# A change to a kernel

A Trainium2 kernel in raw Bass. Each change is traced through the code before it is run; then its result is given, and at the end why.

## The inputs

From the reference program:

~~~python
D_MODEL = 1024
BATCH = 1
SEQ = 512
DEPTH = 1
DEC_BATCH = 8
DEC_SEQ = 1
PAST_LEN = 1024
PAGE_SIZE = 128
HEAD_DIM = 64
POOL_WINDOWS = (2, 4, 8, 16)
POOL_WIDTH = D_MODEL // 4
POOL_GROUP = POOL_WIDTH // len(POOL_WINDOWS)
POOL_STATE = max(POOL_WINDOWS) - 1
NSA_WIDTH = D_MODEL // 2
NSA_HEADS = NSA_WIDTH // HEAD_DIM
NSA_KV_HEADS = 2
NSA_REP = NSA_HEADS // NSA_KV_HEADS
N_BRANCH = 3
CMP_BLOCK = 32
CMP_STRIDE = 16
CMP_HIDDEN = 2 * HEAD_DIM
SEL_BLOCK = 64
SEL_TOPK = 16
CMP_PER_SEL = SEL_BLOCK // CMP_STRIDE
WINDOW = 512
FORCE_BONUS = 1000.0
MEM_LEN = 256
MEM_WIDTH = D_MODEL - POOL_WIDTH - NSA_WIDTH
MEM_HEADS = 4
MEM_HEAD_DIM = MEM_WIDTH // MEM_HEADS
ROPE_DIM = HEAD_DIM // 4
ROPE_THETA = 500000.0
N_EXPERT_GROUPS = 4
EXPERTS_PER_GROUP = 8
TOP_K_INNER = 2
EXPERT_FF = 512
Q_BLOCK = 128
N_KV_SLOTS = 4
NSA_KV_WIDTH = N_BRANCH * 2 * NSA_KV_HEADS * HEAD_DIM
GATE_WIDTH = NSA_HEADS * N_BRANCH
EPS = 1e-6
~~~

The reference program's inputs, by name, type and shape:

~~~text
x_prompt: float32 [1, 512, 1024]
x_sample: float32 [8, 1, 1024]
cache_kv: float32 [1, 80, 128, 4, 2, 64]
cache_win: float32 [1, 8, 512, 2, 2, 64]
state_pool: float32 [1, 8, 15, 256]
cache_mem_kv: float32 [1, 8, 256, 2, 4, 64]
page_table: int32 [8, 8]
mem_prompt: float32 [1, 256, 1024]
g_attn: float32 [1, 1024]
w_in: float32 [1, 1024, 1816]
g_q: float32 [1, 64]
g_k: float32 [1, 3, 64]
pe_cmp: float32 [1, 2, 32, 64]
w_cmp1: float32 [1, 2, 2048, 128]
w_cmp2: float32 [1, 2, 128, 64]
w_pool: float32 [1, 4, 64, 64]
s_pool: float32 [1, 256]
g_mem: float32 [1, 1024]
w_mem_kv: float32 [1, 1024, 512]
g_mq: float32 [1, 64]
g_mk: float32 [1, 64]
g_mix: float32 [1, 1024]
w_out: float32 [1, 1024, 1024]
g_ffn: float32 [1, 1024]
w_router1: float32 [1, 1024, 4]
b_router1: float32 [1, 4]
w_router2: float32 [1, 1024, 4, 8]
b_router2: float32 [1, 4, 8]
w_gate: float32 [1, 4, 8, 1024, 512]
w_up: float32 [1, 4, 8, 1024, 512]
w_down: float32 [1, 4, 8, 512, 1024]
~~~

## The kernel

This version passes the check below. Parts that the changes do not touch are left out, as marked.

~~~python
from contextlib import ExitStack
import concourse.bass as bass
from concourse import mybir
F32 = mybir.dt.float32
BF16 = mybir.dt.bfloat16
I32 = mybir.dt.int32
U32 = mybir.dt.uint32
ALU = mybir.AluOpType
ACT = mybir.ActivationFunctionType
AX = mybir.AxisListType
P = 128
D = 1024
KD = D // P
T = 512
NB = 8
PAST = 1024
PAGE = 128
HD = 64
R, G = 4, 2
H = R * G
MEM = 256
MH = 4
EPS = 1e-6
SCALE = HD ** -0.5
# ... lines 25 to 27 left out
TILES = T // P
# ... lines 29 to 33 left out
ORDER = [0, 1, NB] + list(range(2, NB))
HALVES = [(s, hf) for s in ORDER for hf in range(2 if s < NB else 1)]
KP = ORDER.index(NB)
U0, Q0, K0, M0, V0, G0 = 0, 256, 768, 1152, 1408, 1792
ZW = 1816
ZC = ZW // 4
NG = (V0 - Q0) // HD
FRONT = 2 * ZW + 2 * KD * P + 3 * (V0 - Q0) + HD * MH + 4 * N_ITEMS + 4 * D
# ... lines 42 to 44 left out
CAP = 64
# ... lines 46 to 49 left out
UNIT = KD * FF
HALF = UNIT // 2
RING = 11
PARTS = 4 * KD * CAP + 2 * FF + D
C_ID = 0
C_CAUS = C_ID + P
C_CADD = C_CAUS + P
# ... lines 57 to 72 left out
C_SLOT = C_LAST + 1
CW = C_SLOT + CAP
# ... lines 75 to 82 left out
def constants():
    import numpy as np
    c = np.zeros((P, CW), np.float32)
    i = np.arange(P)
    c[:, C_ID:C_ID + P] = np.eye(P)
    c[:, C_CAUS:C_CAUS + P] = np.where(i[None, :] <= i[:, None], 0.0, NEG)
# ... lines 89 to 99 left out
    for w, win in enumerate(WINDOWS):
# ... lines 101 to 103 left out
        before = ((tout + P - tin < win) & (tout + P - tin > 0)) / np.float32(win)
        first = ((tin <= tout) & (tout - tin < win)) / np.minimum(tout + 1, win).astype(np.float32) - eye
        for j, m in enumerate((own, before, first)):
# ... lines 107 to 126 left out
    turn, at = rank // 16, rank % 16
    c[:, C_SLOT + 32 * (turn // 2) + turn % 2 + 2 * np.where(turn % 2 == 0, at, 15 - at)] = rank
# ... lines 129 to 137 left out
    def then(self, ins):
        self.n += 1
        ins.then_inc(self.sem, 1)
        self.eng.wait_ge(self.sem, self.n)
class Kernel:
    def __init__(self, nc, ins, outs):
        self.nc, self.ins, self.outs = nc, ins, outs
        self.stack = ExitStack()
        self.n_sems, self.stage_sems = 0, []
    def sb(self, name, shape, dt=F32, stack=None):
        return (stack or self.stack).enter_context(self.nc.sbuf_tensor(name, shape, dt))
    def sem(self, name, stack):
        self.n_sems += 1
        s = self.nc.alloc_semaphore(f"{name}_{self.n_sems}")
        if stack is not self.stack:
            self.stage_sems.append(s)
        return s
    def close(self, stage):
        stage.close()
        self.nc.clear_and_free_semaphores(self.stage_sems)
        self.nc.all_engine_barrier()
        self.stage_sems = []
    def c(self, at, n, rows=P):
        return self.consts[0:rows, at:at + n]
    def front_parts(self, sizes):
        parts, at = [], 0
        for n in sizes:
            parts.append(self.front[:, at:at + n])
            at += n
        return parts
    def project(self):
        nc, I, O = self.nc, self.ins, self.outs
        st = ExitStack()
        first, sample = 2, 2 + TILES
# ... lines 172 to 199 stand in the diff
            return memz[:, t, :] if t < first else z[:, t - first, :]
        def groups(t):
            return (0, MH) if t < first else (Q0, NG)
        chunks = [1, 1] + [4] * (TILES + 1)
        self.z_chunks = sum(chunks)
        done = lambda t: sum(chunks[:t])
        def in_psum(t, a):
            if t < first:
# ... lines 208 to 226 stand in the diff
            sp.wait_ge(stored, 32)
            sp.dma_start(self.pages[:, :], I["page_table"]).then_inc(self.pages_in, 16)
            sp.wait_ge(self.pages_in, 16)
            sp.wait_ge(z_in_psum, 2)
            for i in range(2):
                self.load_half(sp, i)
            sp.dma_start(self.w1[:, :, :, :], I["w_cmp1"].rearrange("q (l p) n -> p q l n", p=P)).then_inc(self.w1_in, 16)
            sp.dma_start(self.pe_pos[:, :, :], I["pe"]).then_inc(self.w1_in, 16)
            for i in range(2, 4):
                self.load_half(sp, i)
            k3 = lambda t, r: z[0:r, t, K0:K0 + 384].rearrange("p (b c) -> p b c", b=3)
            v3 = lambda t, r: z[0:r, t, V0:V0 + 384].rearrange("p (b c) -> p b c", b=3)
            for t in range(5):
                r = ROWS[t]
                sp.wait_ge(z_done, first + t + 1)
                if t < TILES:
                    kv, win, at = O["kv_p"], O["win_p"], t * P
                else:
                    kv, win, at = O["kv_s"], None, 0
                dst = kv[at:at + r, :].rearrange("p (b s c) -> p b s c", b=2, s=2)
                sp.dma_start(dst[:, :, 0, :], k3(t, r)[:, 0:2, :]).then_inc(stored, 16)
                sp.dma_start(dst[:, :, 1, :], v3(t, r)[:, 0:2, :]).then_inc(stored, 16)
                if t < TILES:
                    sp.dma_start(win[at:at + r, 0:128], k3(t, r)[:, 2, :]).then_inc(stored, 16)
                    sp.dma_start(win[at:at + r, 128:256], v3(t, r)[:, 2, :]).then_inc(stored, 16)
                else:
                    dst = O["win_s"].rearrange("(b n) c -> b n c", b=NB)[:, T - 1, :]
                    sp.dma_start(dst[:, 0:128], k3(t, r)[:, 2, :]).then_inc(stored, 16)
                    sp.dma_start(dst[:, 128:256], v3(t, r)[:, 2, :]).then_inc(stored, 16)
                    sp.dma_start(O["pool_s"].rearrange("(b n) c -> b n c", b=NB)[:, STATE - 1, :],
                                 z[0:NB, t, U0:U0 + 256]).then_inc(stored, 16)
            sp.dma_start(O["pool_p"], z[P - STATE:P, TILES - 1, U0:U0 + 256]).then_inc(stored, 16)
        def gpsimd(pool):
            pool.wait_ge(win_in, 64)
            src = I["cache_win"].rearrange("(b n) c -> b (n c)", b=NB)
            dst = O["win_s"].rearrange("(b n) c -> b (n c)", b=NB)
            w = (T - 1) * 256
            pool.dma_start(dst[:, 0:w].rearrange("b (a n) -> b a n", a=7), src[:, 256:256 + w].rearrange("b (a n) -> b a n", a=7)).then_inc(self.moved, 16)
            src = I["state_pool"].rearrange("(b n) c -> b (n c)", b=NB)
            dst = O["pool_s"].rearrange("(b n) c -> b (n c)", b=NB)
            pool.dma_start(dst[:, 0:(STATE - 1) * 256], src[:, 256:STATE * 256]).then_inc(self.moved, 16)
# ... lines 268 to 286 stand in the diff
                w = n * HD
                buf = zt(t)[0:r, at:at + w]
                b3 = buf.rearrange("p (n d) -> p n d", d=HD)
                if t == 0:
                    dve.wait_ge(head_in, 16)
                dve.wait_ge(sq_ready, t + 1)
                ch.then(nc.vector.tensor_reduce(gstat[0:r, t, 0:n], junk[0:r, t % 2, 0:w].rearrange("p (n d) -> p n d", d=HD), AX.X, ALU.add))
                nc.vector.tensor_scalar(gstat[0:r, t, 0:n], gstat[0:r, t, 0:n], 1.0 / HD, EPS, ALU.mult, ALU.add).then_inc(gms_ready, 1)
                dve.wait_ge(grms_ready, t + 1)
                ch.then(nc.vector.reciprocal(gstat[0:r, t, 0:n], gstat[0:r, t, 0:n]))
                ch.then(nc.vector.tensor_tensor(b3, b3, gstat[0:r, t, 0:n].unsqueeze(2).broadcast_to([r, n, HD]), ALU.mult))
                last = nc.vector.tensor_tensor(buf, buf, g_head[0:r, V0 - Q0:V0 - Q0 + w] if t < first else g_head[0:r, 0:w], ALU.mult)
                if t < first:
                    last.then_inc(z_done, 1)
                    return
                ch.then(last)
                h3 = zt(t)[0:r, Q0:M0].rearrange("p (n d) -> p n d", d=HD)
                x1, x2 = h3[:, :, 0:8], h3[:, :, 8:16]
                cos = self.c(C_COS + 8 * (t - first), 8, r).unsqueeze(1).broadcast_to([r, 14, 8])
                sin = self.c(C_SIN + 8 * (t - first), 8, r).unsqueeze(1).broadcast_to([r, 14, 8])
                if t == first:
                    dve.wait_ge(consts_in, 16)
                rot = junk[0:r, t % 2, 0:448].rearrange("p (j n d) -> p j n d", j=4, d=8)
                for j, (a, b) in enumerate(((x1, cos), (x2, sin), (x2, cos), (x1, sin))):
                    last = nc.vector.tensor_tensor(rot[:, j, :, :], a, b, ALU.mult)
# ... lines 312 to 324 stand in the diff
            def roots(t):
# ... lines 326 to 363 stand in the diff
                    pe.wait_ge(z_ready, a + 1)
                if t > first:
                    pe.wait_ge(z_ready, done(t - 1) + a + 1)
            def product(t, a, k):
                r = rows[t]
                rhs = w_in[k][:, a * ZC:(a + 1) * ZC] if t >= first else w_mem[:, k, :]
# ... lines 370 to 384 stand in the diff
                        if t == first and k % 2 == 0:
# ... lines 386 to 391 stand in the diff
                        for k in range(KD):
                            product(t, a, k)
        st.close()
        return sync, gpsimd, vector, scalar, tensor
    def load_half(self, sp, i):
        s, hf = HALVES[i]
        dst = self.raw[:, i % 4, :, :, :]
        if s == NB:
            for c in range(2):
                sp.dma_start(dst[:, c, :, 0:256], self.outs["kv_p"][256 * c:256 * c + 256, 0:256].rearrange("(p t) c -> p t c", t=2)).then_inc(self.kv_in[i % 4], 16)
            return
        src = self.ins["cache_kv"].rearrange("(g p t) c -> g p (t c)", p=64, t=2)
        for pg in range(4):
            at = sp.value_load(self.pages[0:1, bass.ds(s * NB + 4 * hf + pg, 1)], min_val=0, max_val=src.shape[0] - 1)
            half = slice(64 * (pg % 2), 64 * (pg % 2) + 64)
            sp.dma_start(dst[half, pg // 2, :, :].rearrange("p t c -> p (t c)"),
                         src[bass.ds(at, 1), :, :].rearrange("g p c -> (g p) c")).then_inc(self.kv_in[i % 4], 16)
    def half_in(self, eng, i):
        eng.wait_ge(self.kv_in[i % 4], sum(32 if HALVES[j][0] == NB else 64 for j in range(i % 4, i + 1, 4)))
    def stream(self):
        nc, I, O = self.nc, self.ins, self.outs
        st = ExitStack()
        S = lambda n: self.sem(n, st)
        raw, w1 = self.raw, self.w1
        kvc = self.xg.rearrange("p u (c a t d) -> p u c a t d", c=2, a=4, t=2)
        NG3 = 3 * G * NC_S
        xk, KsT, KwT, KmT, gxk, _, xv, gxv, _, Q, Qm, w2, w2pad, imp, scb, sst, kTn, gat, g64, hbias, zb, _, winK, memK = self.front_parts(
            (3072, 1024, 512, 512, NG3, 182, 3072, NG3, 290, NB * 72, 2 * NB * 36, 128, 256, 96, 64, 16, 16, 24, 3, 2, 256, 35, 1024, 1024))
        XT = [a.rearrange("p (s g r m) -> p s g r m", s=3, g=G, r=8) for a in (xk, xv)]
        gx = [gxk, gxv]
        gt = self.os_buf[:, 0:2 * NG3].rearrange("p (q n) -> p q n", q=2)
# ... lines 423 to 431 left out
        Vs = self.w_b[:, 0:8192].rearrange("p (b c t d) -> p b c t d", b=NB, c=4, t=2)
        Vw = self.w_b[:, 8192:12288].rearrange("p (b c d) -> p b c d", b=NB, c=4)
        wk_in, mk_in = ([S(f"{n}_in{j}") for j in range(2)] for n in ("wk", "mk"))
        v_in, w_in_, zeroed, steps_d, vs_ready, xt_cleared, pe_ready = (S(n) for n in (
            "v_in", "cmp_w_in", "zeroed", "stream_dve", "vs_ready", "xt_cleared", "pe_ready"))
        small_in_psum, q_ready, turned, out_a, out_d, sorted_ = (S(n) for n in (
            "small_in_psum", "q_ready", "turned", "out_a", "out_d", "sorted"))
        hid_in_psum, hx_ready, he_ready, gel_ready, kc_in_psum, vc_in_psum, kc_ready, vc_ready = (S(n) for n in (
            "hid_in_psum", "hx_ready", "he_ready", "gel_ready", "kc_in_psum", "vc_in_psum", "kc_ready", "vc_ready"))
        gate_out, gate_in, gclamp, gexp, gsig = (S(n) for n in ("gate_out", "gate_in", "gclamp", "gexp", "gsig"))
        scored, cs_in_psum, ec, pc, imp_in_psum, es, ps_ready, pT_in_psum, pT_ready, o_in_psum, oT_ready, os_in_psum = (S(n) for n in (
# ... lines 443 to 448 left out
        first = {s: sum(units[r] for r in ORDER[:j]) for j, s in enumerate(ORDER)}
# ... lines 450 to 453 left out
        def after_half(i):
            s, hf = HALVES[i]
            return first[s] + (2 if s == NB else 5 + hf)
# ... lines 457 to 460 left out
        late = self.w_a[:, 2048:6144]
        Vm = [self.w_a[:, at:at + 2048].rearrange("p (b j d) -> p b j d", b=4, j=2) for at in (6144, 0)]
        ssb, swb, smb = late[0:64, 0:1040], late[0:64, 1040:1568], late[0:32, 2400:2656]
        pTw = late[:, 1568:1824].rearrange("p (a b) -> p a b", a=4)
        pTm = late[:, 1824:1888].rearrange("p (a b) -> p a b", a=2)
        pTs = late[:, 1888:2400].rearrange("p (a b) -> p a b", a=8)
        dgn = late[0:64, 2656:2784].rearrange("p (a b) -> p a b", a=2)
        nw = late[0:NB, 2784:2912].rearrange("p (a b) -> p a b", a=2)
        oa, om = late[:, 2912:3168], late[:, 3168:3680]
        pTc = late[0:64, 3680:3744]
        zb2 = late[0:1, 3744:4000].bitcast(BF16)
        marks = {}
        def vector(dve):
            ch = Chain(dve, steps_d)
            def out(s):
                for u in range(1, units[s], 2):
                    dve.wait_ge(turned, first[s] + u + 1)
                    if u < 4:
                        dst = XT[u % 2][:, slot_of[s], :, :, 32 * (u // 2):32 * (u // 2) + 32]
                        src = ps[:, 5, :].rearrange("p (g m r) -> p g r m", g=G, r=8)
                    else:
                        dst = KsT[:, 512:1024] if u == 5 else KmT[:, :, :].rearrange("p a n -> p (a n)")
                        src = ps[:, 5, :]
                    nc.vector.tensor_copy(dst, src).then_inc(out_d, 1)
# ... lines 485 to 502 left out
            dve.wait_ge(self.heads_done, N_ITEMS)
# ... lines 504 to 512 left out
            for g in range(G):
# ... lines 514 to 516 left out
                for hp in range(2):
                    h = 2 * hp + g
                    ins = nc.vector.tensor_copy(Qm[half, hp, :].rearrange("p (b x) -> p b x", x=36)[:, :, h:h + 1],
                                                cmp_[half, 32 + 8 * hp:40 + 8 * hp].unsqueeze(2))
# ... lines 521 to 523 left out
            nc.vector.reciprocal(gat[:, :], gat[:, :]).then_inc(gsig, 1)
# ... lines 525 to 528 left out
            def weights(j, rows, probs, gate, mark):
                ch.then(nc.vector.reciprocal(sst[0:rows, j, 3:4], sst[0:rows, j, 2:3]))
# ... lines 531 to 563 left out
            ch.then(nc.vector.tensor_scalar(dgn[:, 1, :], self.c(C_ID, 64, 64), swb[:, 512:513], None, ALU.mult))
# ... lines 565 to 578 left out
            for par in range(2):
                out4 = ssb[:, 0:1024].rearrange("p (c t k j) -> p c t k j", c=4, t=2, k=4)
                in4 = sel0[0:64, :, :].rearrange("p a (c t k j) -> p (a c) t k j", c=2, t=2, k=4)
                mask = imp[:, 2, :].rearrange("p (c k) -> p c k", c=4).unsqueeze(3).broadcast_to([64, 4, 4, 32])
# ... lines 583 to 586 left out
            nc.vector.tensor_copy(late[:, 1568:1824], ps[:, 5, 0:256])
            nc.vector.tensor_copy(pTc[0:NC_S, :], ps[0:NC_S, 5, 256:320])
            nc.vector.tensor_copy(late[:, 1824:1888], ps[:, 5, 448:512])
# ... lines 590 to 592 left out
            ch.then(nc.vector.tensor_scalar(dgn[:, 0, :], self.c(C_ID, 64, 64), ssb[:, 1024:1025], None, ALU.mult))
            marks["sp"] = ch.n
            dve.wait_ge(pT_in_psum, 2)
            nc.vector.tensor_copy(late[:, 1888:2400], ps[:, 4, :])
# ... lines 597 to 603 left out
        def sync(sp):
            sp.wait_ge(self.turned_x, N_ITEMS)
            sp.dma_start(w2[:, :, :], I["w_cmp2"].rearrange("q p n -> p q n")).then_inc(w_in_, 16)
            for i in range(4, len(HALVES)):
                half_free(sp, i - 4)
                if HALVES[i][0] == NB:
                    sp.wait_ge(self.stored, 16 * (2 + 4 * TILES + 5 + 1))
                self.load_half(sp, i)
            srcw = I["cache_win"].rearrange("(b p j) c -> b p j c", b=NB, j=4)
            srcm = I["cache_mem"].rearrange("(b p j) c -> b p j c", b=NB, j=2)
# ... lines 614 to 619 left out
        def gpsimd(pool):
            pool.wait_ge(self.turned_x, N_ITEMS)
# ... lines 622 to 627 left out
            def sort(i):
                s, hf = HALVES[i]
                self.half_in(pool, i)
                if i >= 2:
                    r, h = HALVES[i - 2]
                    pool.wait_ge(turned, first[r] + 2 * h + 2)
                else:
                    pool.wait_ge(self.norm_done, N_ITEMS)
# ... lines 636 to 638 left out
                if s < NB:
                    if i == 0:
                        pool.wait_ge(self.z_made, self.z_chunks)
# ... lines 642 to 645 left out
            pool.wait_ge(self.heads_done, N_ITEMS)
# ... lines 647 to 665 left out
        def scalar(act):
            srcw = I["cache_win"].rearrange("(b p j) c -> b p j c", b=NB, j=4)
            srcm = I["cache_mem"].rearrange("(b p j) c -> b p j c", b=NB, j=2)
# ... lines 669 to 673 left out
            def out(s):
                for u in range(0, units[s], 2):
                    act.wait_ge(turned, first[s] + u + 1)
                    if u < 4:
                        dst = XT[u % 2][:, slot_of[s], :, :, 32 * (u // 2):32 * (u // 2) + 32]
                        src = ps[:, 4, :].rearrange("p (g m r) -> p g r m", g=G, r=8)
                    else:
                        dst, src = KsT[:, 0:512] if u == 4 else KwT[:, :], ps[:, 4, :]
                    nc.scalar.copy(dst, src).then_inc(out_a, 1)
                if s + 2 < NB:
                    act.wait_ge(turned, first[s] + 8)
                    load(s + 2)
            def tanh(j, q):
                act.wait_ge(hx_ready, 2 * j + q + 1)
                nc.scalar.activation(gt[:, q, :], gt[:, q, :], ACT.Tanh, scale=0.7978845608028654).then_inc(he_ready, 1)
            out(0)
            act.wait_ge(gclamp, 1)
            nc.scalar.activation(gat[:, :], gat[:, :], ACT.Exp, scale=-1.0).then_inc(gexp, 1)
# ... lines 692 to 702 left out
            nc.scalar.activation(smb[:, :], smb[:, :], ACT.Exp, bias=sst[0:32, 1, 1:2], scale=SCALE,
                                 accum_out=sst[0:32, 1, 2:3]).then_inc(es, 1)
            act.wait_ge(steps_d, marks["wmax"])
            nc.scalar.activation(swb[:, 1:513], swb[:, 1:513], ACT.Exp, bias=sst[:, 2, 1:2], scale=SCALE,
# ... lines 707 to 709 left out
            nc.scalar.activation(scb[:, 0:NC_S], scb[:, 0:NC_S], ACT.Exp, bias=sst[:, 0, 1:2], scale=SCALE,
                                 accum_out=sst[:, 0, 2:3]).then_inc(es, 1)
            act.wait_ge(steps_d, marks["smax"])
            nc.scalar.activation(ssb[:, 0:1025], ssb[:, 0:1025], ACT.Exp, bias=sst[:, 3, 1:2], scale=SCALE,
                                 accum_out=sst[:, 3, 2:3]).then_inc(es, 1)
        def tensor(pe):
            ident = lambda n, at=0: self.consts[at:at + n, C_ID + at:C_ID + at + n]
            def turn(s, u):
                n = first[s] + u
                if n >= 2:
                    pe.wait_ge(out_d if n % 2 else out_a, n // 2)
                dst = ps[:, 4 + n % 2, :]
                if u < 4:
                    i = half_of[s, u // 2]
                    pe.wait_ge(sorted_, i + 1)
                    for c in range(4):
                        src = kvc[:, i % 2, c % 2, 2 * (u % 2) + c // 2, :, :].rearrange("p t d -> p (t d)")
                        ins = nc.tensor.transpose(dst[:, 128 * c:128 * c + 128], src, ident(P))
                elif u < 6:
                    i = half_of[s, u - 4]
                    for c in range(4):
                        ins = nc.tensor.transpose(dst[:, 128 * c:128 * c + 128], raw[:, i % 4, c // 2, c % 2, 256:384], ident(P))
                elif u == 6:
                    pe.wait_ge(wk_in[s % 2], 16 * (s // 2 + 1))
                    for c in range(4):
                        ins = nc.tensor.transpose(dst[:, 128 * c:128 * c + 128], winK[:, s % 2, c, :], ident(P))
                else:
                    pe.wait_ge(mk_in[s % 2], 16 * (s // 2 + 1))
                    for c in range(4):
                        ins = nc.tensor.transpose(dst[:, 128 * c:128 * c + 128], memK[:, s % 2, c % 2, 128 * (c // 2):128 * (c // 2) + 128], ident(P))
                ins.then_inc(turned, 1)
            def small():
                for r in range(R):
                    nc.tensor.transpose(cmp_[:, 8 * r:8 * r + 8], z[0:NB, smp, Q0 + 128 * r:Q0 + 128 * r + 128], ident(NB))
# ... lines 744 to 748 left out
            def compress(j, q, taps):
                if taps[0] == 0:
                    last = ORDER[3 * j + 2]
                    upto = first[last] + min(4, units[last])
# ... lines 753 to 766 left out
            def score(s, part):
                q = Q[:, 64 * s:64 * s + 64]
                if part == 0:
                    if s == 0:
                        pe.wait_ge(q_ready, 1)
                    pe.wait_ge(out_a, (first[s] + 8) // 2)
                    pe.wait_ge(out_d, (first[s] + 8) // 2)
                    nc.tensor.matmul(sel0[0:64, 0, :], q, KsT[:, 0:512], **add)
                    nc.tensor.matmul(win0[64:128, :], q, KwT[:, :], **add)
                elif part == 1:
                    nc.tensor.matmul(sel0[0:64, 1, :], q, KsT[:, 512:1024], **add)
                elif part == 2:
# ... lines 779 to 795 left out
            for j, s in enumerate(ORDER):
# ... lines 797 to 806 left out
                if j == 0:
                    pe.wait_ge(zeroed, 6)
                    pe.wait_ge(self.z_kept, self.z_chunks)
                    for a in range(4):
                        nc.tensor.matmul(ps[:, a, :], zb[0:1, 0:128], zb[0:1, :], start=True, stop=False, skip_group_check=True)
                    pe.wait_ge(self.heads_done, N_ITEMS)
# ... lines 813 to 907 left out
        (area, mT, mz, mkT, rms, state, w_pool, cols, w_router, gate, stt, sq, xin) = self.front_parts(
            (4 * D, KD * NTOK, 1024, 512, 256, 256, 128, 10, KD * 36, TILES * 24, 6 * 32, 8, 2 * D))
# ... lines 910 to 930 left out
    def load_mix(self, sp):
        I = self.ins
        sp.dma_start(self.w_pool, I["w_pool"].rearrange("(a p) d -> p a d", a=2)).then_inc(self.mix_consts_in, 16)
        sp.dma_start(self.state[0:NB * STATE, :], I["state_pool"]).then_inc(self.mix_consts_in, 16)
        with self.nc.allow_non_contiguous_dma("1280 gains"):
            for a, n, src in ((KD, 2, 2 * D), (0, KD, 0)):
                sp.dma_start(self.cols[:, a:a + n], I["mix_rows"][src:src + n * P].rearrange("(k p) -> p k", p=P)).then_inc(self.cols_in, 16)
        for i in range(2):
            sp.dma_start(self.rows4[i], I["x"][OUT_ORDER[i] * P:OUT_ORDER[i] * P + P, :]).then_inc(self.x4_in[i], 16)
        sp.dma_start(self.rows_g, I["mix_rows"][D:].partition_broadcast(P)).then_inc(self.wout_in, 16)
        for j in range(2):
            sp.dma_start(self.w_out[:, 4 * j:4 * j + 4, :], I["w_out"].rearrange("(k p) n -> p k n", k=KD)[:, 4 * j:4 * j + 4, :]).then_inc(self.wout_in, 16)
        sp.dma_start(self.w_router, I["w_router"].rearrange("(p k) n -> p k n", k=KD)).then_inc(self.wout_in, 16)
    def attend(self):
        nc, I, O = self.nc, self.ins, self.outs
        st = ExitStack()
        S = lambda n: self.sem(n, st)
# ... lines 948 to 968 left out
        (squared, ssq_in_psum, ms_ready, root_ready, normed) = (S(n) for n in (
            "squared", "ssq_in_psum", "ms_ready", "root_ready", "normed"))
# ... lines 971 to 1015 left out
        def sync(sp):
            sp.dma_start(self.bands, I["bands"]).then_inc(self.bands_in, 16)
# ... lines 1018 to 1038 left out
        def tensor(pe):
# ... lines 1040 to 1075 left out
            def turn(v):
                t, kind, k = values[v]
                w = (t + 1) * P
                for j in (1, 0):
                    pe.wait_ge(weighed_d if j else weighed, need[v] + 1)
                    if v >= 1:
                        pe.wait_ge(pT_d if j else pT_a, v)
                    for c in range(4):
                        if kind == "cmp":
                            ins = nc.tensor.transpose(ps[0:NC_P, 4 + j, 128 * c:128 * c + 128], probC[:, t % 2, j, 32 * c:32 * c + NC_P], ident)
                        elif kind == "mem":
                            ins = nc.tensor.transpose(ps[:, 4 + j, 128 * c:128 * c + 128], probM[:, t % 2, j, 128 * c:128 * c + 128], ident)
                        else:
                            ins = nc.tensor.transpose(ps[:, 4 + j, 128 * c:128 * c + 128], probS[:, int(kind == "win"), j, w * c + 128 * k:w * c + 128 * k + 128], ident)
                    ins.then_inc(p_turned_d if j else p_turned, 1)
            def value(v):
# ... lines 1092 to 1094 left out
                if kind == "cmp":
                    if t == 0:
                        pe.wait_ge(ms_ready, 1)
# ... lines 1098 to 1100 left out
                if kind == "mem":
# ... lines 1102 to 1104 left out
                    else:
                        pe.wait_ge(ms_ready, t + 2)
# ... lines 1107 to 1163 left out
            def ssq(a):
                pe.wait_ge(squared, a + 1)
                if a >= 1:
                    pe.wait_ge(ms_ready, a + 1)
# ... lines 1168 to 1199 left out
        def vector(dve):
# ... lines 1201 to 1240 left out
            def factor(u):
# ... lines 1242 to 1253 left out
                if kind == "mem":
                    nc.vector.reciprocal(f, total).then_inc(factors, 1)
# ... lines 1256 to 1264 left out
                else:
                    nc.vector.tensor_tensor(pr, pr, f[:, n:2 * n].unsqueeze(2).broadcast_to([P, n, w]), ALU.mult).then_inc(weighed_d, 1)
            def pool_ms():
                dve.wait_ge(ssq_in_psum, 1)
                nc.vector.tensor_scalar(rows_p, ps[:, 6, :], 1.0 / 256, EPS, ALU.mult, ALU.add).then_inc(ms_ready, 1)
# ... lines 1270 to 1280 left out
            def ms(a):
# ... lines 1282 to 1290 left out
                ins.then_inc(ms_ready, 1)
            def scale(a):
# ... lines 1293 to 1334 left out
        def scalar(act):
            act.wait_ge(gclamp, 1)
            nc.scalar.activation(gate[:, :, :], gate[:, :, :], ACT.Exp, scale=-1.0).then_inc(gexp, 1)
            for n in range(0, len(pre), 2):
                act.wait_ge(turned, n + 1)
                nc.scalar.activation(pre[n][1], ps[:, 4, :], ACT.Copy, scale=-SCALE if n in queries else 1.0).then_inc(out_a, 1)
            def exp(u):
# ... lines 1342 to 1350 left out
                else:
                    n = shape(u)[0]
                    for i in range(2 * n):
                        ins = nc.scalar.activation(pr[:, i // n, i % n, :], sc[:, i // n, i % n, :], ACT.Exp, bias=stt[:, u % 6, 0, i:i + 1],
                                                   scale=-1.0, accum_out=stt[:, u % 6, 2, i:i + 1])
# ... lines 1356 to 1363 left out
            def take(v):
# ... lines 1365 to 1369 left out
                nc.scalar.copy(pT[0:rows, v % 2, 0, :], ps[0:rows, 4, :]).then_inc(pT_a, 1)
            def out(t):
                act.wait_ge(valued, end_of[t] + 1)
                nc.scalar.copy(mT[:, 2:6, t * P:t * P + P], ps[:, 6, :].rearrange("p (k n) -> p k n", k=4))
                nc.scalar.copy(mT[:, 6:8, t * P:t * P + P], ps[:, 7, 0:256].rearrange("p (k n) -> p k n", k=2)).then_inc(o_out, 1)
            def root(a):
                act.wait_ge(ms_ready, a + 2)
                nc.scalar.activation(rms_of[a], rms_of[a], ACT.Sqrt).then_inc(root_ready, 1)
# ... lines 1378 to 1381 left out
            nc.scalar.copy(rT[:, 0, 0:T], ps[:, 6, :]).then_inc(rT_a, 1)
            act.wait_ge(self.cols_in, 32)
            for a in range(2):
                act.wait_ge(y_in_psum, a + 1)
                nc.scalar.activation(mT[:, a, 0:T], ps[:, 6 + a, :], ACT.Copy, scale=cols[:, KD + a:KD + a + 1]).then_inc(y_out, 1)
                nc.scalar.activation(sqT[:, 4 * a:4 * a + 4, :].rearrange("p k n -> p (k n)"), ps[:, 6 + a, :], ACT.Square, scale=cols[:, KD + a:KD + a + 1]).then_inc(y_squared, 1)
            for v in range(NV):
# ... lines 1389 to 1401 left out
                if v == 8:
                    act.wait_ge(ms_ready, 1)
# ... lines 1404 to 1410 left out
    def mix(self):
        nc, I, O = self.nc, self.ins, self.outs
        st = ExitStack()
        S = lambda n: self.sem(n, st)
# ... lines 1415 to 1417 left out
        wout_in, x_in = self.wout_in, self.x4_in
# ... lines 1419 to 1433 left out
        stored = [S(f"h_stored{j}") for j in range(2)]
# ... lines 1435 to 1440 left out
        def sync(sp):
            sp.wait_ge(valued, NV)
            for i in range(2, NT):
                t = OUT_ORDER[i]
                sp.dma_start(xin[i][0:ROWS[t], :], I["x"][t * P:t * P + ROWS[t], :]).then_inc(x_in[i], 16)
            between = [(6, 7), (0, 1), (2,), (10,), (3,)]
            for i, t in enumerate(OUT_ORDER):
# ... lines 1448 to 1450 left out
                if i == 3:
                    sp.wait_ge(stored[1], 32)
# ... lines 1453 to 1457 left out
                sp.dma_start(self.hn_dram[t * P:t * P + r, :], hn[0:r, i % 2, :]).then_inc(stored[i % 2], 16)
                sp.dma_start(O["y"][t * P:t * P + r, :], h[i][0:r, :]).then_inc(stored[i % 2], 16)
            for u in (4, 9):
                self.load_unit(sp, u)
            sp.wait_ge(stored[0], 32 * ((NT + 1) // 2))
            sp.wait_ge(stored[1], 32 * (NT // 2))
# ... lines 1464 to 1467 left out
        def gpsimd(pool):
# ... lines 1469 to 1472 left out
            pool.wait_ge(stored[0], 32 * ((NT + 1) // 2))
            pool.wait_ge(stored[1], 32 * (NT // 2))
# ... lines 1475 to 1477 left out
        def tensor(pe, last_ssq):
# ... lines 1479 to 1548 left out
            for hot, bank, done in ((hot_tok, 0, table_in_psum), (hot_w, 1, w_table_in_psum)):
# ... lines 1550 to 1557 left out
                ins.then_inc(done, 1)
            stay_awake(4)
        def scalar(act):
            def route(i):
# ... lines 1562 to 1565 left out
                nc.scalar.copy(hT[:, i % 2, :, 0:r], ps[:, 4:6, :].rearrange("p a (k t) -> p (a k) t", t=P)[:, :, 0:r]).then_inc(hT_ready, 1)
# ... lines 1567 to 1580 left out
        def vector(dve, late_scales):
# ... lines 1582 to 1592 left out
            def norm_h(i):
# ... lines 1594 to 1596 left out
                dve.wait_ge(x_in[i], 16)
                if i >= 2:
                    dve.wait_ge(stored[i % 2], 32 * (i // 2))
                if t < TILES:
                    nc.vector.tensor_tensor(h[i][0:r, :].rearrange("p (a n) -> p a n", a=2), ps[0:r, b:b + 2, :],
                                            xin[i][0:r, :].rearrange("p (a n) -> p a n", a=2), ALU.add).then_inc(h_read, 1)
                else:
                    dve.wait_ge(h_copied, 1)
                    nc.vector.tensor_tensor(h[i][0:r, :], spread[0:r, :], xin[i][0:r, :], ALU.add).then_inc(h_read, 1)
                dve.wait_ge(h_read, i + 1)
                ch.then(nc.vector.tensor_tensor_reduce(hn[0:r, i % 2, :], h[i][0:r, :], h[i][0:r, :], 1.0, 0.0, ALU.mult, ALU.add, sq[0:r, 2:3]))
                nc.vector.tensor_scalar(sq[0:r, 0:1], sq[0:r, 2:3], 1.0 / D, EPS, ALU.mult, ALU.add).then_inc(hms, 1)
# ... lines 1609 to 1611 left out
            def weigh_last():
                i, rows = NT - 1, hn[:, (NT - 1) % 2, :]
                dve.wait_ge(x_in[i], 16)
                dve.wait_ge(stored[i % 2], 32 * (i // 2))
# ... lines 1616 to 1622 left out
                nc.vector.tensor_scalar(sq[:, 0:1], sq[:, 2:3], 1.0 / D, EPS, ALU.mult, ALU.add).then_inc(hms, 1)
# ... lines 1624 to 1672 left out
            nc.vector.tensor_tensor(slot_hot, rank.unsqueeze(2).broadcast_to([P, 2 * NT, CAP]),
                                    self.c(C_SLOT, CAP).unsqueeze(1).broadcast_to([P, 2 * NT, CAP]), ALU.is_equal).then_inc(hot_ready, 1)
# ... lines 1675 to 1680 left out
            nc.vector.tensor_tensor(hot_w, one, each(pw.unsqueeze(3)), ALU.mult).then_inc(hot_w_ready, 1)
# ... lines 1682 to 1733 left out
    def load_unit(self, sp, u, parts=(0, 1)):
# ... lines 1735 to 1747 left out
    def experts(self):
        nc, I, O = self.nc, self.ins, self.outs
        st = ExitStack()
        S = lambda n: self.sem(n, st)
        ps, xg, xg_in, unit_in = self.ps, self.xg, self.xg_in, self.unit_in
        FH = FF // 2
        _, _, xT, gc, hh, yb = self.front_parts((UNIT, UNIT, 4 * KD * CAP, 2 * FH, 2 * FH, D))
        hT = self.c(C_CAUS, KF * CAP)
        xT = xT.rearrange("p (j k s) -> p j k s", j=2, k=KD)
        gc, hh, yb = (a.rearrange("p (j n) -> p j n", j=2) for a in (gc, hh, yb))
        hT = hT.rearrange("p (k s) -> p k s", k=KF // 2)
        (x_turned, xT_ready, gate_done, up_done, ge_ready, hh_ready, h_turned, hT_ready, y_in_psum, y_copied, y_out, steps) = (
            S(n) for n in ("x_turned", "xTe_ready", "gate_done", "up_done", "ge_ready", "hh_ready",
                           "h_turned", "hTe_ready", "ye_in_psum", "y_copied", "y_out", "experts_dve"))
        rows = O["y"].rearrange("n (a d) -> (n a) d", a=2)
# ... lines 1763 to 1782 left out
        def sync(sp):
# ... lines 1784 to 1791 left out
            with needed(sp):
# ... lines 1793 to 1795 left out
                with sp.Fori(0, NOVER) as j:
# ... lines 1797 to 1800 left out
                    sp.dma_start(self.w_a[:, 2 * UNIT:3 * UNIT].rearrange("p (h j d) -> p h j d", h=2, d=D), vd[bass.ds(e, 1), :, :, :, :].rearrange("e p h j d -> (e p) h j d")).then_inc(o_w_in, 16)
# ... lines 1802 to 1828 left out
        def tensor(pe):
            def turn(out, rows, chunks):
                m, w = rows.shape
                ident = self.consts[0:m, C_ID:C_ID + m]
                for k in range(chunks):
                    dst, src = ps[:, out, m * k:m * k + m], rows[:, k:w:chunks]
                    if k == 0:
                        ins = nc.tensor.matmul(dst, src, ident, start=True, stop=True)
                    else:
                        ins = nc.tensor.transpose(dst, src, ident)
                return ins
            def arrived(u, half):
                pe.wait_ge(unit_in[half][u % RING], 16 * (u // RING + 1))
            def gate_up(n):
                pe.wait_ge(xT_ready, n // 2 * 2 + 2)
                slot = n % 2
                for m, bank, done in ((0, slot, gate_done), (1, 2 + slot, up_done)):
                    w = [self.gate_or_up(3 * n + m, j) for j in range(2)]
                    for k in range(KD):
                        if k % 4 == 0:
                            arrived(3 * n + m, k // 4)
                        for h in range(2):
                            ins = nc.tensor.matmul(ps[h * CAP:h * CAP + CAP, bank, 0:FH], xT[:, n // 2 % 2, k, CAP * slot:CAP * slot + CAP], w[k // 4][:, k % 4, h * FH:h * FH + FH],
                                                   start=(k == 0), stop=(k == KD - 1))
                            if k == KD - 1:
                                ins.then_inc(done, 1)
                        if k == KD // 2 - 1:
                            ins.then_inc(first_half, 1)
            def turn_x(p, half):
                if half == 0:
                    pe.wait_ge(xg_in[p % 2], 16 * (p // 2 + 1))
                if 2 * p + half >= 1:
                    pe.wait_ge(xT_ready, 2 * p + half)
# ... lines 1862 to 1880 left out
            def turn_h(n):
                pe.wait_ge(hh_ready, n + 1)
                turn(5, hh[:, n % 2, :], KF // 2).then_inc(h_turned, 1)
# ... lines 1884 to 1893 left out
            with needed(pe):
# ... lines 1895 to 1902 left out
                with pe.Fori(0, NOVER) as j:
                    pe.wait_ge(o_xg_in, j * 16 + 16)
                    turn(4, xg[0:CAP, 0, :], KD).then_inc(o_x_turned, 1)
# ... lines 1906 to 1914 left out
                    turn(5, hh[:, 0, :], KF // 2).then_inc(o_h_turned, 1)
# ... lines 1916 to 1922 left out
        def vector(dve):
            ch = Chain(dve, steps)
            def take_x(p, half):
                dve.wait_ge(x_turned, 2 * p + half + 1)
                nc.vector.tensor_copy(xT[:, p % 2, 4 * half:4 * half + 4, :].rearrange("p k s -> p (k s)"), ps[:, 4, :]).then_inc(xT_ready, 1)
# ... lines 1928 to 2003 left out
        def scalar(act):
            def tanh(n):
# ... lines 2006 to 2008 left out
                nc.scalar.activation(gc[:, n % 2, :], ps[0:2 * CAP, n % 2, 0:FH], ACT.Tanh, scale=0.5).then_inc(ge_ready, 1)
            def take_y(n):
# ... lines 2011 to 2013 left out
                nc.scalar.activation(yb[:, n % 2, :], ps[0:2 * CAP, 6 + n % 2, :], ACT.Copy, scale=self.slot_w[:, n:n + 1]).then_inc(y_copied, 1)
# ... lines 2015 to 2019 left out
            with needed(act):
                act.wait_ge(y_out, 16 * NEXP)
                with act.Fori(0, NOVER) as j:
                    act.wait_ge(o_gate_up, j + 1)
                    nc.scalar.activation(gc[:, 0, :], ps[:, 0, 0:FH], ACT.Tanh, scale=0.5).then_inc(o_ge, 1)
                    act.wait_ge(o_y_psum, j + 1)
                    nc.scalar.activation(yb[:, 0, :], ps[:, 6, :], ACT.Copy, scale=self.slot_w[:, bass.ds(j + NEXP, 1)]).then_inc(o_y_ready, 1)
        return st, (sync, gpsimd, vector, scalar, tensor)
    def run(self):
        nc = self.nc
        sb = self.sb
        with self.stack:
# ... lines 2032 to 2035 left out
            self.w_b = sb("w_b", [P, 3 * KD * FF])
# ... lines 2037 to 2047 left out
            self.consts = sb("consts", [P, CW])
# ... lines 2049 to 2065 left out
            late = 2 * UNIT + PARTS
# ... lines 2067 to 2071 left out
def kernel(**inputs):
# ... lines 2073 to 2085 left out
    arrays = {
# ... lines 2087 to 2092 left out
        "g_head": np.concatenate([np.tile(f["g_q"][0], H), np.repeat(f["g_k"][0][:, None], G, 1).reshape(-1),
# ... lines 2094 to 2114 left out
    ins = {k: nc.dram_tensor(f"in_{k}", v.shape, mybir.dt.from_np(v.dtype), kind="ExternalInput").ap() for k, v in arrays.items()}
    outs = {k: nc.dram_tensor(f"out_{k}", s, F32, kind="ExternalOutput").ap() for k, s in shapes.items()}
# ... lines 2117 to 2124 left out
~~~

## The check

Each version is built for the chip and then run in the instruction-level simulator with its race detector on. The run must end, and the outputs must be finite and agree with the reference within bounds. A version can fail by a data race, a semaphore race, a deadlock, NaN or inf, wrong values, a read of memory that it has not written, or a refusal by the build. The simulator fills memory that was never written with NaN and refuses most reads of bytes that still belong to an earlier tile.

## Change 1, to the kernel above

~~~diff
--- before.py
+++ after.py
@@ -172,28 +172,30 @@
         n_items = sample + 1
         rows = [P, P] + ROWS
         early = self.w_b[:, 0:6 * ZW].rearrange("p (k n) -> p k n", n=ZW)
-        late, xT, junk, g_head, stat, xn, g_rows = self.front_parts(
-            (2 * ZW, 2 * KD * P, 2 * (V0 - Q0), V0 - Q0 + HD * MH, n_items * 4, 2 * D, 2 * D))
+        late, xT, junk, g_head, stat, g_cols, scratch, xbuf = self.front_parts(
+            (2 * ZW, 2 * KD * P, 2 * (V0 - Q0), V0 - Q0 + HD * MH, n_items * 4, 2 * KD, D, 3 * D - 2 * KD))
         late = late.rearrange("p (k n) -> p k n", n=ZW)
         xT = xT.rearrange("p (j k n) -> p j k n", j=2, k=KD)
-        junk, xn, g_rows = (a.rearrange("p (j n) -> p j n", j=2) for a in (junk, xn, g_rows))
+        junk = junk.rearrange("p (j n) -> p j n", j=2)
+        g_cols = g_cols.rearrange("p (j k) -> p j k", j=2)
         stat = stat.rearrange("p (t n) -> p t n", n=4)
         w_in = [early[:, k, :] for k in range(6)] + [late[:, k, :] for k in range(KD - 6)]
         w_mem = self.raw[:, 2:4, :, :, :].rearrange("p s a b c -> p (s a b) c")
         xin2 = self.xg
-        xin = [xin2[:, 0, :], xin2[:, 1, :], self.w_b[:, 6 * ZW:6 * ZW + D]]
+        xin = [xin2[:, 0, :], xin2[:, 1, :], self.w_b[:, 6 * ZW:6 * ZW + D], xbuf[:, 0:D], xbuf[:, D:2 * D]]
         gstat = self.w_b[:, 6 * ZW + D:6 * ZW + D + n_items * NG].rearrange("p (t n) -> p t n", n=NG)
         S = lambda n: self.sem(n, st)
-        consts_in, gains_in, head_in, win_in, wmem_in = S("consts_in"), S("gains_in"), S("head_in"), S("win_in"), S("wmem_in")
-        x_in = [S(f"x_in{j}") for j in range(3)]
+        ident_in, consts_in, gains_in, head_in = S("ident_in"), S("consts_in"), S("gains_in"), S("head_in")
+        win_in, wmem_in = S("win_in"), [S(f"wmem_in{j}") for j in range(2)]
+        x_in = [S(f"x_in{j}") for j in range(len(xin))]
         dve_step = S("dve_step")
-        xn_ready, xT_in_psum, xT_ready, z_in_psum, z_ready = (S(n) for n in (
-            "xn_ready", "xT_in_psum", "xT_ready", "z_in_psum", "z_ready"))
+        rstd_ready, row_scaled, xT_in_psum, xT_ready, z_in_psum, z_ready = (S(n) for n in (
+            "rstd_ready", "row_scaled", "xT_in_psum", "xT_ready", "z_in_psum", "z_ready"))
         ms_ready, rms_ready, sq_ready, gms_ready, grms_ready, z_done, stored = (S(n) for n in (
             "ms_ready", "rms_ready", "sq_ready", "gms_ready", "grms_ready", "z_done", "stored"))
         pz, pt = self.pz, self.pt
         z = self.z
-        self.norm_done, self.turned_x, self.z_made, self.z_kept, self.heads_done, self.stored = xn_ready, xT_in_psum, z_in_psum, z_ready, z_done, stored
+        self.norm_done, self.turned_x, self.z_made, self.z_kept, self.heads_done, self.stored = ms_ready, xT_in_psum, z_in_psum, z_ready, z_done, stored
         memz = self.raw[:, 0, 0, :, :]
         xs = [I["mem"][j * P:(j + 1) * P, :] for j in range(2)] + [I["x"][t * P:t * P + ROWS[t], :] for t in range(5)]
         def zt(t):
@@ -208,19 +210,25 @@
                 return pz[:, t, :]
             return pz[:, a, 0:ZC] if t < sample else pz[32 * a:32 * a + NB, a, 0:ZC]
         def sync(sp):
-            sp.dma_start(xin[0][0:rows[0], :], xs[0]).then_inc(x_in[0], 16)
-            sp.dma_start(self.consts[:, :], I["consts"]).then_inc(consts_in, 16)
-            sp.dma_start(g_rows[:, :, :], I["g_rows"].partition_broadcast(P)).then_inc(gains_in, 16)
-            sp.dma_start(w_mem[:, :, :], I["w_mem"].rearrange("(p k) n -> p k n", k=KD)).then_inc(wmem_in, 16)
-            sp.dma_start(xin[1][0:rows[1], :], xs[1]).then_inc(x_in[1], 16)
+            def load_x(t):
+                sp.dma_start(xin[t % len(xin)][0:rows[t], :], xs[t]).then_inc(x_in[t % len(xin)], 16)
+            load_x(0)
+            sp.dma_start(self.consts[:, C_ID:C_ID + P], I["consts"][:, C_ID:C_ID + P]).then_inc(ident_in, 16)
+            for j in range(2):
+                sp.dma_start(w_mem[:, 4 * j:4 * j + 4, :], I["w_mem"].rearrange("(p k) n -> p k n", k=KD)[:, 4 * j:4 * j + 4, :]).then_inc(wmem_in[j], 16)
+                load_x(j + 1)
             for j in range(4):
                 sp.dma_start(early[:, 2 * j:2 * j + 2, :] if j < 3 else late[:, :, :], I["w_in"].rearrange("(p k) n -> p k n", k=KD)[:, 2 * j:2 * j + 2, :]).then_inc(win_in, 16)
                 if j == 0:
                     sp.dma_start(g_head[:, :], I["g_head"].partition_broadcast(P)).then_inc(head_in, 16)
-                    sp.dma_start(xin[2][0:rows[2], :], xs[2]).then_inc(x_in[2], 16)
-            for t in range(3, n_items):
-                sp.wait_ge(xn_ready, t - 2)
-                sp.dma_start(xin[t % 3][0:rows[t], :], xs[t]).then_inc(x_in[t % 3], 16)
+                if j == 2:
+                    load_x(3)
+            sp.dma_start(self.consts[:, C_CAUS:CW], I["consts"][:, C_CAUS:CW]).then_inc(consts_in, 16)
+            load_x(4)
+            for t in range(5, n_items):
+                sp.wait_ge(xT_in_psum, t - 4)
+                sp.wait_ge(ms_ready, t - 4)
+                load_x(t)
             for j in range(2):
                 sp.wait_ge(z_done, j + 1)
                 sp.dma_start(O["mem_p"][j * P:(j + 1) * P, :], memz[:, j, :]).then_inc(stored, 16)
@@ -268,19 +276,22 @@
         def vector(dve):
             ch = Chain(dve, dve_step)
             def norm(t):
-                r = rows[t]
-                dve.wait_ge(x_in[t % 3], 16 * (t // 3 + 1))
-                if t >= 2:
-                    dve.wait_ge(xT_in_psum, t - 1)
-                ch.then(nc.vector.tensor_tensor_reduce(xn[0:r, t % 2, :], xin[t % 3][0:r, :], xin[t % 3][0:r, :], 1.0, 0.0,
+                r, x = rows[t], xin[t % len(xin)]
+                dve.wait_ge(x_in[t % len(xin)], 16 * (t // len(xin) + 1))
+                ch.then(nc.vector.tensor_tensor_reduce(scratch[0:r, :], x[0:r, :], x[0:r, :], 1.0, 0.0,
                                                        ALU.mult, ALU.add, stat[0:r, t, 0:1]))
                 nc.vector.tensor_scalar(stat[0:r, t, 1:2], stat[0:r, t, 0:1], 1.0 / D, EPS, ALU.mult, ALU.add).then_inc(ms_ready, 1)
                 dve.wait_ge(rms_ready, t + 1)
-                ch.then(nc.vector.reciprocal(stat[0:r, t, 3:4], stat[0:r, t, 2:3]))
+                nc.vector.reciprocal(stat[0:r, t, 3:4], stat[0:r, t, 2:3]).then_inc(rstd_ready, 1)
+            def take_x(t):
+                r = rows[t]
                 if t == 0:
                     dve.wait_ge(gains_in, 16)
-                nc.vector.scalar_tensor_tensor(xn[0:r, t % 2, :], xin[t % 3][0:r, :], stat[0:r, t, 3:4],
-                                               g_rows[0:r, 1 if t < first else 0, :], ALU.mult, ALU.mult).then_inc(xn_ready, 1)
+                dve.wait_ge(xT_in_psum, t + 1)
+                if t >= 2:
+                    dve.wait_ge(z_in_psum, done(t - 1))
+                nc.vector.tensor_tensor(xT[:, t % 2, :, 0:r], pt[:, :, 0:r], g_cols[:, 1 if t < first else 0, :].unsqueeze(2).broadcast_to([P, KD, r]),
+                                        ALU.mult).then_inc(xT_ready, 1)
             def heads(t):
                 r = rows[t]
                 at, n = groups(t)
@@ -312,13 +323,17 @@
                 ch.then(last)
                 nc.vector.tensor_tensor(x1, rot[:, 0, :, :], rot[:, 1, :, :], ALU.subtract)
                 nc.vector.tensor_tensor(x2, rot[:, 2, :, :], rot[:, 3, :, :], ALU.add).then_inc(z_done, 1)
+            take_x(0)
             norm(0)
             norm(1)
             for t in range(n_items):
+                if t + 1 < n_items:
+                    take_x(t + 1)
                 if t + 2 < n_items:
                     norm(t + 2)
                 heads(t)
         def scalar(act):
+            act.dma_start(g_cols[:, :, :], I["g_rows"].rearrange("j (p k) -> p j k", k=KD)).then_inc(gains_in, 16)
             def root(t):
                 act.wait_ge(ms_ready, t + 1)
                 nc.scalar.activation(stat[0:rows[t], t, 2:3], stat[0:rows[t], t, 1:2], ACT.Sqrt).then_inc(rms_ready, 1)
@@ -326,38 +341,42 @@
                 n = groups(t)[1]
                 act.wait_ge(gms_ready, t + 1)
                 nc.scalar.activation(gstat[0:rows[t], t, 0:n], gstat[0:rows[t], t, 0:n], ACT.Sqrt).then_inc(grms_ready, 1)
-            def take_x(t):
-                act.wait_ge(xT_in_psum, t + 1)
-                if t >= 2:
-                    act.wait_ge(z_in_psum, done(t - 1))
-                nc.scalar.copy(xT[:, t % 2, :, 0:rows[t]], pt[:, :, 0:rows[t]]).then_inc(xT_ready, 1)
             root(0)
             root(1)
-            take_x(0)
             for t in range(n_items):
                 r = rows[t]
-                if t + 1 < n_items:
-                    take_x(t + 1)
-                if t + 2 < n_items:
-                    root(t + 2)
+                act.wait_ge(rstd_ready, t + 1)
                 for a in range(chunks[t]):
                     act.wait_ge(z_in_psum, done(t) + a + 1)
                     dst = memz[:, t, :] if t < first else z[0:r, t - first, a * ZC:(a + 1) * ZC]
-                    nc.scalar.copy(dst, in_psum(t, a)).then_inc(z_ready, 1)
+                    if t < sample:
+                        nc.scalar.activation(dst, in_psum(t, a), ACT.Copy, scale=stat[0:r, t, 3:4]).then_inc(z_ready, 1)
+                    else:
+                        nc.scalar.copy(dst, in_psum(t, a)).then_inc(z_ready, 1)
                 act.wait_ge(z_ready, done(t + 1))
                 at, n = groups(t)
                 if t >= 2:
                     act.wait_ge(z_done, t - 1)
                 nc.scalar.activation(junk[0:r, t % 2, 0:n * HD], zt(t)[0:r, at:at + n * HD], ACT.Square).then_inc(sq_ready, 1)
+                if t + 2 < n_items:
+                    root(t + 2)
                 roots(t)
+                if t + 2 == sample:
+                    act.wait_ge(rstd_ready, n_items)
+                    x = xin[sample % len(xin)][0:NB, :]
+                    nc.scalar.activation(scratch[0:NB, :], x, ACT.Copy, scale=stat[0:NB, sample, 3:4]).then_inc(row_scaled, 1)
         def tensor(pe):
             def turn(t):
-                r = rows[t]
-                pe.wait_ge(xn_ready, t + 1)
+                r, x = rows[t], xin[t % len(xin)]
+                if t < sample:
+                    pe.wait_ge(x_in[t % len(xin)], 16 * (t // len(xin) + 1))
+                else:
+                    pe.wait_ge(row_scaled, 1)
+                    x = scratch
                 if t >= 1:
                     pe.wait_ge(xT_ready, t)
                 for k in range(KD):
-                    ins = nc.tensor.transpose(pt[:, k, 0:r], xn[0:r, t % 2, k:D:KD], self.c(C_ID, r, r))
+                    ins = nc.tensor.transpose(pt[:, k, 0:r], x[0:r, k:D:KD], self.c(C_ID, r, r))
                 ins.then_inc(xT_in_psum, 1)
             def bank_free(t, a):
                 if t == first and a < 2:
@@ -370,15 +389,20 @@
                 ins = nc.tensor.matmul(in_psum(t, a), xT[:, t % 2, k, 0:r], rhs, start=(k == 0), stop=(k == KD - 1))
                 if k == KD - 1:
                     ins.then_inc(z_in_psum, 1)
-            pe.wait_ge(consts_in, 16)
+            pe.wait_ge(ident_in, 16)
             turn(0)
             for t in range(n_items):
-                if t + 1 < n_items:
+                if first < t < sample:
                     turn(t + 1)
                 pe.wait_ge(xT_ready, t + 1)
-                if t == 0:
-                    pe.wait_ge(wmem_in, 16)
-                if t == first or t == sample:
+                if t < first:
+                    for k in range(KD):
+                        if t == 0 and k % 4 == 0:
+                            pe.wait_ge(wmem_in[k // 4], 16)
+                        product(t, 0, k)
+                        if k == 3:
+                            turn(t + 1)
+                elif t == first or t == sample:
                     for a in range(4):
                         bank_free(t, a)
                     for k in range(KD):
@@ -386,6 +410,8 @@
                             pe.wait_ge(win_in, 16 * (k // 2 + 1))
                         for a in range(4):
                             product(t, a, k)
+                        if t == first and k == 5:
+                            turn(t + 1)
                 else:
                     for a in range(chunks[t]):
                         bank_free(t, a)
~~~

### Trace

1. The diff, in order.
- Hunk 1: `front_parts` drops `xn` and `g_rows` and adds `g_cols` (2*KD), `scratch` (D) and `xbuf` (3*D-2*KD). `xin` grows from 3 to 5 buffers. New semaphores are `ident_in`, `wmem_in[2]`, `rstd_ready`, `row_scaled` and two more in `x_in`, and `self.norm_done` becomes `ms_ready`.
- Hunk 2 (sync): `load_x`, split constants, split `w_mem`, loads 5 and 6 gated on `xT_in_psum` and `ms_ready`.
- Hunk 3 (vector): `norm` writes `scratch`; `take_x` moves to DVE and multiplies `pt` by `g_cols` into `xT`.
- Hunk 4 (vector loop, scalar start): new order, `g_cols` DMA on ACT.
- Hunk 5 (scalar, tensor): evacuation scales by `stat[...,3:4]`; the sample row is scaled into `scratch`; `turn` reads raw x.
- Hunks 6 and 7 (tensor loop): for t = 0, 1 and 2 `turn(t+1)` moves into the product loops.

2. Layout. The old tail is 4 + 4*D style space: xn 2048 + g_rows 2048 = 4096. The new tail is 16 + 1024 + 3056 = 4096, so FRONT still fits. With V0-Q0 = 1152 the offsets are late 0, xT 3632, junk 5680, g_head 7984, stat 9392, g_cols 9420:9436, scratch 9436:10460, xbuf 10460:13516. `xbuf[:, D:2*D]` ends at 2048 of 3056, inside.

3. Are the gains arranged properly? `x[0:r, k:D:KD]` puts column p*8+k on partition p. `"j (p k) -> p j k"` gives g_cols[p,j,k] = g[p*8+k]. They match. The last dim is 8 contiguous elements. `take_x` has one PSUM input and one SBUF input on DVE, a legal pair, with an SBUF output.

4. Is the algebra kept? Items 0..5 evacuate with `scale=stat[0:r, t, 3:4]` after `act.wait_ge(rstd_ready, t + 1)`. Item 6 comes from rows pre-scaled into `scratch`, then a plain copy. Row scaling commutes with the matmul, so values agree.

5. x buffers. Item 5 goes to xin[0] after xT_in_psum >= 1 and ms_ready >= 1; item 6 goes to xin[1] after 2 and 2. The readers of items 0 and 1 are `turn` and the reduction; `ch.then` waits for the reduction before the `ms_ready` instruction. Counts: x_in[0] is 16 then 32, and `turn(5)` waits 16*(5//5+1) = 32. `norm(6)` waits x_in[1] >= 32. Closed.

6. `scratch`: norm(6) is its last DVE writer. ACT waits `rstd_ready, n_items` = 7 before writing it, and PE waits `row_scaled` 1 before reading. Closed.

7. Deadlock? ACT does Square(t) before root(t+2); DVE does norm(t+2) before heads(t). Trip t=0: DVE take_x(1) needs turn(1), which PE issues after k=3 of item 0, with xT_ready 1 from take_x(0). norm(2) waits rms_ready 3; ACT reaches root(2) after Square(0), which needs z_in_psum 1, and PE gives that without DVE's heads. Middle trip t=2: turn(3) follows k=5 and needs xT_ready 3, already held; take_x(3) waits z_in_psum done(2) = 2. Trip t=4: take_x(5) needs turn(5) and z_in_psum 10; norm(6) then raises ms_ready 7, ACT does root(6), DVE raises rstd_ready 7 and runs heads(4), ACT does roots(4), then `row_scaled`. PE at t=5 gets turn(6) with xT_ready 6 from take_x(5). Last: take_x(6) needs xT_in_psum 7 and z_in_psum 14, whose products precede item 5's. No cycle.

8. `pt` and `xT` reuse. `turn(t)` waits `xT_ready, t`, so DVE has read the previous transpose. `take_x(t)` waits done(t-1), so the products of item t-2 have finished with that xT half. Closed.

9. Constants. In `project` PE needs only the identity (`ident_in`). The first printed DVE use, cos/sin at t == first, waits `consts_in`. `w_mem` halves are awaited at k=0 and k=4 of item 0. Closed for the printed lines.

10. Which stream code overlaps with project's tail? `stream` waits on project's semaphores, for example `pool.wait_ge(self.turned_x, N_ITEMS)` and later `pool.wait_ge(self.heads_done, N_ITEMS)`, so both run in one stage over the same `front`. Its layout, with NC_S = 63 inferred, is xk 0:3072, KsT/KwT/KmT to 5120, gxk to 5498, 182 unused to 5680, xv to 8752, gxv to 9130, 290 unused to 9420, Q 9420:9996, Qm to 10572, w2 to 10700, small buffers to 11433, 35 unused to 11468, winK to 12492, memK to 13516. The total equals FRONT and the unused pieces end exactly at the old project boundaries, which supports 63. The 290 unused columns shelter `stat`. Q starts where `xn` used to start.

11. Is Q's area dead when stream writes it? Before, 9420:11468 was xn, whose last reader was the final transpose, so xT_in_psum = 7 meant it was free. Now 9420:9436 is `g_cols`. Its last reader is `take_x(6)`, which starts after `dve.wait_ge(xT_in_psum, t + 1)` = 7. So `turned_x` = 7 no longer frees these bytes; xT_ready 7 would.

12. Who writes Q first? `Q[:, 64*s:64*s+64]` in an NB*72 buffer is a block pattern that needs zeros before queries are placed. PE does `pe.wait_ge(zeroed, 6)` before its own heads_done wait. The zero fills are not printed; lines 622 to 627, directly after Pool's `turned_x` wait, are the natural place. If Pool fills Q there, the fill and take_x(6)'s read of g_cols are released by the same increment from turn(6) and nothing orders them. The fill would also zero the gains for the sample tokens if it won. Nothing printed makes Pool wait on `xT_ready`. A fill on DVE behind `dve.wait_ge(self.heads_done, N_ITEMS)` in `stream` would instead be ordered after take_x(6).

13. Other overlaps. w2's DMA (10572:10700, after turned_x 7) falls in xin[3], last read by item 3. winK/memK cover xin[4], read by norm(4) and turn(4); even a wait on `norm_done` 7 comes after both, since norm(6) follows norm(4) and take_x(5). Pool's xg writes wait for turned_x 7, and that follows ACT's read of xin[1] through `row_scaled`. `stat` stays in unused columns. Only g_cols is exposed.

14. Weighing. Values, counts and progress close. The remaining fault is the lifetime of `g_cols`: read after xT_in_psum 7, while its bytes became the head of Q, whose clearing very probably runs behind just that count. The filling line is unseen, which leaves room for a pass. The forecast is a data race on SBUF between Pool's clear of Q and DVE's take_x(6).

Verdict before the run: it fails with a data race (chance of passing: 27 in 100).

### Result

The version failed with a semaphore race.

~~~text
SemaphoreRace: PE (I-1884) waits for semaphore $135 win_in_36 >= 32, which can be met by SP (I-478) (incremented it to 32) and also by SP (I-481) (incremented it to 64): on hardware the wait may pass after either.
~~~

## Trying a fix

PE's wait for `win_in` >= 32 counts the copies `j` = 0 and 1, but I-481, SP's increment to 64, is ordered neither after the wait nor after both counted increments. SP issues all four copies on one semaphore with no wait between them, and their packets spread over engines that finish independently, so later shares can fill the 32. Before the change, `turn(3)` preceded these waits; through `xn_ready` 4 it needed the `x_in[0]` load issued after all four copies. Moving it behind `k == 5`, with the item loaded earlier, most likely removed that cover. A repair can let each wait name its own copy. Four semaphores do so and keep the early product. Pool's single wait for 64 becomes four waits here; no other printed line uses `win_in`.

~~~diff
--- before.py
+++ after.py
@@ -187,5 +187,5 @@
         S = lambda n: self.sem(n, st)
         ident_in, consts_in, gains_in, head_in = S("ident_in"), S("consts_in"), S("gains_in"), S("head_in")
-        win_in, wmem_in = S("win_in"), [S(f"wmem_in{j}") for j in range(2)]
+        win_in, wmem_in = [S(f"win_in{j}") for j in range(4)], [S(f"wmem_in{j}") for j in range(2)]
         x_in = [S(f"x_in{j}") for j in range(len(xin))]
         dve_step = S("dve_step")
@@ -219,5 +219,5 @@
                 load_x(j + 1)
             for j in range(4):
-                sp.dma_start(early[:, 2 * j:2 * j + 2, :] if j < 3 else late[:, :, :], I["w_in"].rearrange("(p k) n -> p k n", k=KD)[:, 2 * j:2 * j + 2, :]).then_inc(win_in, 16)
+                sp.dma_start(early[:, 2 * j:2 * j + 2, :] if j < 3 else late[:, :, :], I["w_in"].rearrange("(p k) n -> p k n", k=KD)[:, 2 * j:2 * j + 2, :]).then_inc(win_in[j], 16)
                 if j == 0:
                     sp.dma_start(g_head[:, :], I["g_head"].partition_broadcast(P)).then_inc(head_in, 16)
@@ -266,5 +266,6 @@
             sp.dma_start(O["pool_p"], z[P - STATE:P, TILES - 1, U0:U0 + 256]).then_inc(stored, 16)
         def gpsimd(pool):
-            pool.wait_ge(win_in, 64)
+            for j in range(4):
+                pool.wait_ge(win_in[j], 16)
             src = I["cache_win"].rearrange("(b n) c -> b (n c)", b=NB)
             dst = O["win_s"].rearrange("(b n) c -> b (n c)", b=NB)
@@ -408,5 +409,5 @@
                     for k in range(KD):
                         if t == first and k % 2 == 0:
-                            pe.wait_ge(win_in, 16 * (k // 2 + 1))
+                            pe.wait_ge(win_in[k // 2], 16)
                         for a in range(4):
                             product(t, a, k)
~~~

Each of the four semaphores has one copy and one full count of 16, so no other copy can meet a wait. PE waits at k = 0, 2, 4 and 6, and Pool waits for all four, so no cycle appears. Three more semaphores are needed, a small risk. The larger one is what the message hid: step 11's `g_cols`, read by `take_x(6)` while a likely clear of `Q` is released by the same `turned_x` count of 7. Chance of passing: 42 in 100.

The patched version failed with a data race.

~~~text
RaceCondition: Single-core race (core 0)
READ(room) without proper synchronization with prior op WRITE(room) which is Pool instruction #8, but this READ is only synchronized with Pool instructions through #4.
Prior Instruction I-1499 :  PL Memset out=[dt.float32@room_set+9420:[[22596, 128], [1, 576]]] mode=Const constant=0  update:S[zeroed_67]++1
Current Instruction I-188 : DVE TensorTensor wait:S[z_in_psum_52]>=14 out=[dt.float32@room_set+3632:[[22596, 128], [128, 8], [1, 8]]] in=[dt.float32@ps_set+2048:[[4096, 128], [128, 8], [1, 8]], dt.float32@room_set+9420:[[22596, 128], [1, 8], [0, 8]]] op=AluOpType.mult  update:S[xT_ready_51]++1
~~~

### A second try, on top of the first

The first fault is gone: the run no longer names `win_in`, and the fault it hid now shows. It is the one steps 11 and 12 of the trace found: DVE I-188, the multiply of `take_x(6)`, reads the 8 `g_cols` columns at 9420, and Pool I-1499 clears the 576 columns of `Q` from 9420. Pool waits only for `turned_x` 7, which `turn(6)` raises and which also releases that multiply; nothing orders the two. The line that set it off is the move of `take_x` to DVE with gains laid where `xn` stood. Pool has to learn that `take_x(6)` has read: `xT_ready` 7, raised by that very multiply, says so. One wait after the `turned_x` wait covers every later Pool fill and leaves the layout alone. The printed w2 copy under `turned_x` misses these columns.

~~~diff
--- before.py
+++ after.py
@@ -197,4 +197,5 @@
         z = self.z
         self.norm_done, self.turned_x, self.z_made, self.z_kept, self.heads_done, self.stored = ms_ready, xT_in_psum, z_in_psum, z_ready, z_done, stored
+        self.x_taken = xT_ready
         memz = self.raw[:, 0, 0, :, :]
         xs = [I["mem"][j * P:(j + 1) * P, :] for j in range(2)] + [I["x"][t * P:t * P + ROWS[t], :] for t in range(5)]
@@ -647,4 +648,5 @@
         def gpsimd(pool):
             pool.wait_ge(self.turned_x, N_ITEMS)
+            pool.wait_ge(self.x_taken, N_ITEMS)
             nc.gpsimd.memset(zb, 0.0).then_inc(zeroed, 1)
             nc.gpsimd.memset(Q, 0.0).then_inc(zeroed, 1)
~~~

`xT_ready` is raised once per item, so 7 means the last multiply has read `g_cols`, and the clear follows it. That multiply needs only `turn(6)` and `z_in_psum` 14, neither of which depends on Pool's work in `stream`, so no cycle appears. No space or semaphore is added. The remaining risk is another lifetime released by `norm_done`, which the change made an earlier event, in left-out lines; the printed overlaps close. Chance of passing: 76 in 100.

The patched version passed the check.

The pass confirms that ordering Pool's clear of `Q` after `take_x(6)` ends the second race; the patched version was not run on a chip. Both faults are cured, and the early product stays. The new wait also holds back Pool work in `stream` that never touches `g_cols`. Placed between `nc.gpsimd.memset(zb, 0.0)` and `nc.gpsimd.memset(Q, 0.0)`, it would leave the clear of `zb` free and still order the clear of `Q`. No run tested Pool's four `win_in` waits alone.

## Why change 1 failed

A partial count of a semaphore that several DMAs in flight raise does not say which of them landed. The Trainium skill (DMA page) says that a later DMA's early engine completions can fill the count before the earlier data lands, so a chip can be harmed. It also says that completion is not FIFO per issuing engine. Before the change these lines were most likely covered only through a later load of SP, which rested on the order of issue.

The second fault has its own rule: a count frees bytes only if the last reader of those bytes comes before the increment. `turned_x` did that for `xn`, read by the transposes; it does not for `g_cols`, read after them.

The trace in hindsight. No step visited `win_in`. Step 9 checked `ident_in`, `consts_in` and the `w_mem` halves, then stopped. Step 7 followed turn(3) to "follows k=5" but asked only about a cycle, not which ordering the move took away from `pe.wait_ge(win_in, 16 * (k // 2 + 1))`. The printed code showed four increments of one semaphore, partial waits, and beside them the new `wmem_in[j]`, one per DMA. With the skill's rule on shared DMA semaphores, that pointed to a semaphore race.

Steps 11 and 12 were right about `g_cols`: the first try's run reported exactly that data race, with Pool's fill as the writer, once the semaphore race no longer hid it. The false claim is step 14's "Values, counts and progress close": the partial counts of `win_in` did not close, so `g_cols` was not "the remaining fault". The forecast named a real fault, but not the one that the checker met first. The patched version passed with both mended.

To carry over. When a change moves a wait-bearing block past waits for partial counts of a semaphore that several DMAs raise, check what still orders those DMAs before the waits; one semaphore per DMA removes the dependence. When it moves a buffer's last read, check again each count that frees those bytes.
